# A change to a kernel

A Trainium2 kernel in Tile for eight cores. Each change is traced through the code before it is run; then its result is given, and at the end why.

## The inputs

From the reference program:

~~~python
D_MODEL = 1024
BATCH = 1
SEQ = 2048
DEPTH = 1
N_META = 16
MIX_WIDTH = 2 * D_MODEL
DN_HEAD_DIM = 128
DN_WIDTH = D_MODEL
DN_HEADS = DN_WIDTH // DN_HEAD_DIM
DN_CONV = 4
CHUNK = 64
SC_WIDTH = MIX_WIDTH - DN_WIDTH
SC_CONV = 3
EPS = 1e-6
SPLITS = (
    3 * DN_WIDTH,
    4 * DN_WIDTH,
    4 * DN_WIDTH + DN_HEADS,
    4 * DN_WIDTH + 2 * DN_HEADS,
    4 * DN_WIDTH + 2 * DN_HEADS + SC_WIDTH,
    4 * DN_WIDTH + 2 * DN_HEADS + 2 * SC_WIDTH,
    4 * DN_WIDTH + 2 * DN_HEADS + 3 * SC_WIDTH,
)
IN_COLS = 4 * DN_WIDTH + 2 * DN_HEADS + 4 * SC_WIDTH
kernel_name = "hymba_gdn_shortconv_hybrid"
_drawn_inputs = setup_float32
def setup_float32(seed: int = 0) -> dict:
    key = jax.random.key(0)
    ks = jax.random.split(key, 12)
    x = jax.random.normal(ks[0], (BATCH, SEQ, D_MODEL), jnp.float32)
    meta_tokens = jax.random.normal(ks[1], (N_META, D_MODEL), jnp.float32)
    norm_g = 1.0 + 0.02 * jax.random.normal(ks[2], (DEPTH, D_MODEL), jnp.float32)
    w_in = jax.random.normal(ks[3], (DEPTH, D_MODEL, IN_COLS), jnp.float32) * (D_MODEL ** -0.5)
    dn_conv_w = jax.random.normal(ks[4], (DEPTH, DN_CONV, 3 * DN_WIDTH), jnp.float32) * (DN_CONV ** -0.5)
    dn_A_log = jnp.log(jax.random.uniform(ks[5], (DEPTH, DN_HEADS), jnp.float32, 1.0, 16.0))
    dt = jnp.exp(jax.random.uniform(ks[6], (DEPTH, DN_HEADS), jnp.float32, np.log(1e-3), np.log(1e-1)))
    dn_dt_bias = dt + jnp.log(-jnp.expm1(-dt))
    dn_out_g = 1.0 + 0.02 * jax.random.normal(ks[7], (DEPTH, DN_HEAD_DIM), jnp.float32)
    sc_conv_w = jax.random.normal(ks[8], (DEPTH, SC_CONV, SC_WIDTH), jnp.float32) * (SC_CONV ** -0.5)
    w_out = jax.random.normal(ks[9], (DEPTH, MIX_WIDTH, D_MODEL), jnp.float32) * (MIX_WIDTH ** -0.5)
    final_g = 1.0 + 0.02 * jax.random.normal(ks[10], (D_MODEL,), jnp.float32)
    return {"x": x, "meta_tokens": meta_tokens, "norm_g": norm_g, "w_in": w_in,
            "dn_conv_w": dn_conv_w, "dn_A_log": dn_A_log, "dn_dt_bias": dn_dt_bias,
            "dn_out_g": dn_out_g, "sc_conv_w": sc_conv_w, "w_out": w_out, "final_g": final_g}
def setup_float32(seed=0):
    import zlib
    import numpy as np
    out = dict(_drawn_inputs(seed))
    spreads = {}
    factors = {'meta_tokens': 3.271, 'norm_g': 2.956, 'dn_out_g': 7.781, 'final_g': 2.921}
    for name, (base, spread) in spreads.items():
        noise = np.random.default_rng([zlib.crc32(name.encode()), seed]).standard_normal(out[name].shape)
        drawn = base * np.exp(spread * noise) if base else spread * noise
        out[name] = __import__('jax').numpy.asarray(drawn.astype(out[name].dtype))
    for name, factor in factors.items():
        out[name] = (out[name] * factor).astype(out[name].dtype)
    return out
def setup_inputs():
    return {k: jnp.asarray(v).astype(jnp.bfloat16) for k, v in setup_float32(0).items()}
~~~

## The kernel

This version passes the check below. Parts that the changes do not touch are left out, as marked.

~~~python
import numpy as np
import ml_dtypes
import concourse.bass as bass
from concourse import mybir
BF = mybir.dt.bfloat16
F32 = mybir.dt.float32
ALU = mybir.AluOpType
ACTF = mybir.ActivationFunctionType
GROUP = [list(range(8))]
D = 1024
NM = 16
NT = 17
POS = NT * 128
EPS = 1e-6
LEVELS = (2, 4, 8, 16, 32, 64)
NEG = -1e30
def input_shard_spec():
    return {}
def _consts():
    i = np.arange(128)
    ident = np.eye(128, dtype=np.float32)
    cum = (i[:, None] <= i[None, :]).astype(np.float32)
# ... lines 23 to 31 left out
class Sched:
    def __init__(self):
        self.t = 0.0
        self.eng = {"A": 0.0, "D": 0.0, "P": 0.0, "X": 0.0}
        self.ev = {}
        self.chains = []
    def add(self, prio, gen):
        self.chains.append([prio, 0.0, None, gen])
    def run(self):
        while self.chains:
# ... lines 42 to 56 left out
            except StopIteration:
                self.chains = [d for d in self.chains if d is not c]
                continue
            if r[0] == "wait":
                c[2] = r[1]
            elif r[0] == "sig":
# ... lines 63 to 69 left out
            else:
# ... lines 71 to 78 left out
                c[1] = now + 0.1 if r[1] else self.t
                for e, d in (r[2] if len(r) > 2 else ()):
                    self.eng[e] = max(self.eng[e], self.t) + d
def kernel(tc, ins, outs):
    nc = tc.nc
    out = outs[0]
    V, S, P, T = nc.vector, nc.scalar, nc.gpsimd, nc.tensor
    x, w_in, w_out = ins["x"], ins["w_in"], ins["w_out"]
    pid = nc.partition_id()
    cbf, cf32 = _consts()
    cbf_d = nc.inline_tensor(cbf, name="cbf")
    cf32_d = nc.inline_tensor(cf32, name="cf32")
    def after(inst, dep):
        tc.add_manual_dep(inst.ins, dep.ins.name,
                          mybir.DependencyInfo(mybir.DependencyClass.Sync, mybir.DependencyReason.DATA), reason="order")
    with (
        tc.sbuf_pool(name="big", bufs=1) as big,
        tc.sbuf_pool(name="work", bufs=2) as work,
        tc.psum_pool(name="ps", bufs=1) as ps,
    ):
        xo = big.tile([128, 2, D], BF, name="xo")
        nc.sync.dma_start(out=xo[:, 0, :], in_=x[0, bass.ds(pid * 128, 128), :])
        C = big.tile([128, cbf.shape[1]], BF, name="C")
        nc.scalar.dma_start(out=C[:, 0:512], in_=cbf_d[:, 0:512])
        pr = big.tile([24, 128], BF, name="pr")
        nc.scalar.dma_start(out=pr[0:8, :], in_=ins["norm_g"][0].rearrange("(k p) -> k p", p=128))
        nc.sync.dma_start(out=xo[:, 1, :], in_=x[0, bass.ds(pid * 128 + 1024, 128), :])
        ident = C[:, 0:128]
        strict = C[:, 128:256]
        incl = C[:, 256:384]
        m1t = C[:, 384:512]
        levm = {b: C[:, 512 + 128 * n:640 + 128 * n] for n, b in enumerate(LEVELS[:-1])}
        xm = big.tile([NM, D], BF, name="xm", tag="mixc1")
        nc.scalar.dma_start(out=xm[:], in_=ins["meta_tokens"][:, :])
        wv = w_in[0].rearrange("(k p) c -> p k c", p=128)
        wqkv = big.tile([128, 3, 8, 128], BF, name="wqkv", tag="wqkv")
        for s in (2, 1, 0):
            nc.sync.dma_start(out=wqkv[:, s], in_=wv[:, :, bass.ds(pid * 128 + s * 1024, 128)])
        cw = ins["dn_conv_w"]
        for j in range(4):
            nc.sync.dma_start(
                out=pr[8 + 3 * j:11 + 3 * j, :],
                in_=cw[0, j].rearrange("(s c) -> s c", s=3)[:, bass.ds(pid * 128, 128)],
            )
        nc.sync.dma_start(out=pr[20:23, :], in_=ins["sc_conv_w"][0, :, bass.ds(pid * 128, 128)])
        nc.sync.dma_start(out=pr[23:24, :], in_=ins["dn_out_g"][:, :])
        hd = big.tile([128, 2], BF, name="hd")
        nc.sync.dma_start(out=hd[:, 0:1], in_=ins["dn_A_log"][0:1, bass.ds(pid, 1)].to_broadcast([128, 1]))
        nc.sync.dma_start(out=hd[:, 1:2], in_=ins["dn_dt_bias"][0:1, bass.ds(pid, 1)].to_broadcast([128, 1]))
        onesf = big.tile([128, 128], F32, name="onesf")
        ones1 = big.tile([128, 1], BF, name="ones1")
        V.memset(ones1[:], 1.0)
        mhalf = big.tile([128, 4], F32, name="mhalf")
        V.memset(mhalf[:], -0.5)
        eb = big.tile([128, 1], F32, name="eb")
        V.memset(eb[:], EPS)
        hm = big.tile([128, 8, 128], BF, name="hm", tag="hm")
        V.memset(hm[:], 0.0)
        V.memset(onesf[:], 1.0)
        hmine = [big.tile([128, 8, 128], BF, name=f"hmine{i}", tag=f"hmine{i}") for i in range(2)]
        hx = [big.tile([128, 8, 8, 128], BF, name=f"hx{i}", tag=f"hx{i}") for i in range(2)]
        def rsq(a):
            p, n = a.shape
            P.tensor_scalar(a, a, EPS, None, ALU.add)
            P.tensor_tensor(a, a, mhalf[0:p, 0:n], ALU.pow)
        def stats(src, n):
            ss = work.tile([128, 1], F32, name="ss", bufs=3)
            xs = work.tile([128, D], BF, name="xs", tag="xs", bufs=3)
            S.activation(xs[:n], src, ACTF.Square, scale=1.0 / 32, accum_out=ss[:n])
            rsq(ss[:n])
            return xs, ss
        def scaled(src, n, st):
            xs, ss = st
            V.tensor_scalar(xs[:n], src, ss[:n], None, ALU.mult)
            return xs
        ms = tc.manual_schedule(engines={mybir.EngineType.PE, mybir.EngineType.DVE, mybir.EngineType.Pool})
        ms.__enter__()
        BT = ("mm", "mm", "dA", "dA", "dB", "dB")
        bank_n = [0]
        def bank(shape, name):
            tag = BT[bank_n[0] % 6]
            bank_n[0] += 1
            return ps.tile(shape, F32, name=name, tag=tag, bufs=2)
        def transp(xs, n, k0, k1):
            pt = bank([128, 4, 128], "pt")
            for k in range(k0, k1):
                T.matmul(pt[:, k - k0, 0:n], lhsT=xs[:n, k * 128:(k + 1) * 128],
                         rhs=ident[0:n, 0:n], start=True, stop=True)
            return pt
        st0 = stats(xo[:, 0, :], 128)
        st1 = stats(xo[:, 1, :], 128)
        xs0 = scaled(xo[:, 0, :], 128, st0)
        pp = ps.tile([128, 24], F32, name="pp", tag="s", bufs=1)
        T.matmul(pp[:, 0:8], lhsT=pr[0:8, :], rhs=ident[0:8, 0:8], start=True, stop=True)
        gT = big.tile([128, 8], F32, name="gT")
        V.tensor_copy(gT[:], pp[:, 0:8])
        PIECES = ((0, 0, 2), (0, 2, 5), (0, 5, 8), (1, 0, 4), (1, 4, 8))
        bc = []
        xss = {0: xs0}
        with tc.collective(replica_groups=GROUP, shared_outs=[hx[0][:], hx[1][:]], sems=len(PIECES)) as cc:
            for n, (i, k0, k1) in enumerate(PIECES):
                if i not in xss:
                    xss[i] = scaled(xo[:, i, :], 128, st1)
                pt = transp(xss[i], 128, k0, k1)
                V.tensor_tensor(hmine[i][:, k0:k1, :], pt[:, 0:k1 - k0, :],
                                gT[:, k0:k1].unsqueeze(2).to_broadcast([128, k1 - k0, 128]), ALU.mult)
                cc.remote_dma_broadcast_einops(
                    hx[i][:, :, k0:k1, :].rearrange("p r k t -> p r (k t)"),
                    hmine[i][:, k0:k1, :].rearrange("p k t -> p (k t)"),
                    remote_sem=cc.sems[n], repeat="R p c -> S p R c")
                bc.append(cc.last_trigger)
            for n, (i, k0, k1) in enumerate(PIECES):
                cc.wait_inc(cc.sems[n], 16, acquire=[hx[i][:, :, k0:k1, :]])
        prT = big.tile([128, 24], F32, name="prT")
        dog = prT[:, 23:24]
        hdf = big.tile([128, 2], F32, name="hdf")
        na = big.tile([128, 1], F32, name="na")
        def meta():
            pp = ps.tile([128, 24], F32, name="pp2", tag="s", bufs=1)
            T.matmul(pp[:], lhsT=pr[:], rhs=ident[0:24, 0:24], start=True, stop=True)
            V.tensor_copy(prT[:, 8:20], pp[:, 8:20])
            V.tensor_scalar(prT[:, 20:23], pp[:, 20:23], 0.5, None, ALU.mult)
            V.tensor_copy(prT[:, 23:24], pp[:, 23:24])
            V.tensor_copy(hdf[:], hd[:])
            S.activation(na[:], hdf[:, 0:1], ACTF.Exp)
            V.tensor_scalar(na[:], na[:], -1.0, None, ALU.mult)
            xs = scaled(xm[:], NM, stats(xm[:], NM))
            pt = ps.tile([128, 8, NM], F32, name="ptm", tag="s", bufs=1)
            for k in range(8):
                T.matmul(pt[:, k, :], lhsT=xs[:NM, k * 128:(k + 1) * 128], rhs=ident[0:NM, 0:NM], start=True, stop=True)
            V.tensor_tensor(hm[:, :, 112:128], pt[:], gT[:].unsqueeze(2).to_broadcast([128, 8, NM]), ALU.mult)
        def late(o, i_, n=2):
            after(nc.sync.dma_start(out=o, in_=i_), bc[n])
        wab = big.tile([128, 8, 16], BF, name="wab")
        late(wab[:], wv[:, :, 4096:4112], 1)
        wab1 = big.tile([128, 8, 2], BF, name="wab1")
        late(wab1[:, :, 0:1], wv[:, :, bass.ds(pid + 4096, 1)])
        late(wab1[:, :, 1:2], wv[:, :, bass.ds(pid + 4104, 1)])
        cum = big.tile([128, 128], F32, name="cum")
        late(cum[:], cf32_d[:, :])
        wz = big.tile([128, 8, 128], BF, name="wz")
        late(wz[:], wv[:, :, bass.ds(pid * 128 + 3072, 128)], 4)
        wsc = big.tile([128, 4, 8, 128], BF, name="wsc")
        for s in (1, 2, 0, 3):
            late(wsc[:, s], wv[:, :, bass.ds(pid * 128 + 4112 + s * 1024, 128)], 4)
        late(C[:, 512:], cbf_d[:, 512:], 4)
        wo = big.tile([128, 16, D], BF, name="wo")
        wov = w_out[0].rearrange("(k p) c -> p k c", p=128)
        for n in (2, 3, 0, 1):
            late(wo[:, 4 * n:4 * n + 4, :], wov[:, 4 * n:4 * n + 4, :], 4)
        fg = big.tile([128, D], BF, name="fg")
        late(fg[:], ins["final_g"][:].unsqueeze(0).to_broadcast([128, D]), 4)
        qk = big.tile([128, 2, POS], BF, name="qk")
        vT = big.tile([128, POS], BF, name="vT")
        P.memset(qk[:, :, 0:112], 0.0)
        P.memset(vT[:, 0:112], 0.0)
        pre = [big.tile([128, 3 + NM + 2048], BF, name=f"pre{s}", tag=f"pre{s}") for s in range(3)]
        for s in range(3):
            P.memset(pre[s][:, 0:3], 0.0)
        abm = big.tile([128, 8, 2, 2], F32, name="abm")
        sp = big.tile([128, 2, NT], F32, name="sp")
        abr = big.tile([128, 8, 2, 2], F32, name="abr")
        abz = big.tile([128, 2], F32, name="abz")
        def exchange(dst, src):
            with tc.collective(replica_groups=GROUP, shared_outs=[dst], sems=1) as cc:
                cc.remote_dma_broadcast_einops(dst, src, remote_sem=cc.sems[0], rearrange="R p S c -> S p R c")
                cc.wait_inc(cc.sems[0], 16, acquire=[dst])
        def gates_ab():
            pab = ps.tile([128, 3, 16], F32, name="pab", tag="s", bufs=1)
            for i in range(2):
                for k in range(8):
                    T.matmul(pab[:, i, :], lhsT=hmine[i][:, k, :], rhs=wab[:, k, :], start=(k == 0), stop=(k == 7))
            for k in range(8):
                T.matmul(pab[:, 2, 0:2], lhsT=hm[:, k, :], rhs=wab1[:, k, :], start=(k == 0), stop=(k == 7))
            V.tensor_copy(abm[:].rearrange("p s i h -> p i h s"), pab[:, 0:2, :].rearrange("p i (h s) -> p i h s", h=2))
            V.tensor_copy(abz[:], pab[:, 2, 0:2])
            exchange(abr[:].rearrange("p r i h -> p r (i h)"), abm[:].rearrange("p s i h -> p s (i h)"))
        G = big.tile([128, 2, NT], F32, name="G")
        g = big.tile([128, NT], F32, name="g")
        def gates_g():
            for h, sc, bi in ((0, 1.0, hdf[:, 1:2]), (1, -1.0, 0.0)):
                S.activation(sp[:, h, 0:1], abz[:, h:h + 1], ACTF.Softplus, scale=sc, bias=bi)
                S.activation(sp[:, h, 1:17].rearrange("p (i r) -> p r i", i=2), abr[:, :, :, h], ACTF.Softplus, scale=sc, bias=bi)
            V.tensor_scalar(g[:], sp[:, 0, :], na[:], None, ALU.mult)
        def gates_cum():
            pg = ps.tile([128, 2, NT], F32, name="pg", tag="s", bufs=1)
            T.matmul(pg[:, 0, :], lhsT=cum[:], rhs=g[:], start=True, stop=True)
            T.matmul(pg[:, 1, :], lhsT=onesf[:], rhs=g[:], start=True, stop=True)
            V.tensor_copy(G[:], pg[:])
        pss = ps.tile([128, 2, NT], F32, name="pss", tag="o", bufs=1)
        zs = big.tile([128, 2048], BF, name="zs")
        def rhs_of(wi, k):
            w = wi - 1
            return hx[w // 2][:, 4 * (w % 2):4 * (w % 2) + 4, k, :]
        def gproj(w, wi, dst_ps):
            for k in range(8):
                rhs = hm[:, k, 112:128] if wi == 0 else rhs_of(wi, k)
                T.matmul(dst_ps, lhsT=w[:, k, :], rhs=rhs, start=(k == 0), stop=(k == 7))
                if wi:
                    yield (0.263, ())
            if wi == 0:
                yield (0.2, ())
        def drain(gen):
            for _ in gen:
                pass
        def span(wi):
            return (0, NM) if wi == 0 else (NM + 512 * (wi - 1), 512)
        taps = lambda s: [prT[:, 8 + 3 * j + s:9 + 3 * j + s] for j in range(4)]
        lag = []
        def conv(wi, s, pm):
            t0, n = span(wi)
            S.copy(pre[s][:, 3 + t0:3 + t0 + n], pm[:, 0:n])
            cv = work.tile([128, 512], BF, name="cv", tag="cv", bufs=5)
            tp = taps(s)
            S.activation(cv[:, 0:n], pm[:, 0:n], ACTF.Copy, scale=tp[3])
            if wi:
                c0 = work.tile([128, 512], BF, name="c0", tag="cv", bufs=5)
                P.tensor_tensor(c0[:, 0:n], pre[s][:, t0:t0 + n], tp[0].to_broadcast([128, n]), ALU.mult)
            def tap(j):
                V.scalar_tensor_tensor(cv[:, 0:n], pre[s][:, t0 + j:t0 + j + n], tp[j], cv[:, 0:n], ALU.mult, ALU.add)
            def fin():
                if wi:
                    V.tensor_tensor(cv[:, 0:n], cv[:, 0:n], c0[:, 0:n], ALU.add)
                else:
                    tap(0)
                dst = (qk[:, s, :] if s < 2 else vT[:])[:, 112 + t0:112 + t0 + n]
                S.activation(dst, cv[:, 0:n], ACTF.Silu)
                if s == 0:
                    pend.append(squares(wi))
            lag.append([lambda: tap(2), lambda: tap(1), fin])
            step_conv()
        def step_conv():
            for one in list(lag):
                one.pop(0)()
                if not one:
                    lag.remove(one)
        def squares(wi):
            t0, n = span(wi)
            lo, hi = (0, 128) if wi == 0 else (112 + t0, 112 + t0 + n)
            sqk = work.tile([128, 2, 512], BF, name="sqk", tag="xs", bufs=3)
            V.tensor_tensor(sqk[:, :, 0:hi - lo], qk[:, :, lo:hi], qk[:, :, lo:hi], ALU.mult)
            return sqk, lo, hi
        def ssq(args):
            sqk, lo, hi = args
            for c in range(lo // 128, hi // 128):
                for s in range(2):
                    T.matmul(pss[:, s, c:c + 1], lhsT=sqk[:, s, c * 128 - lo:(c + 1) * 128 - lo], rhs=ones1[:],
                             start=True, stop=True)
        def z_window(wi):
            pz = bank([128, 512], "pz")
            drain(gproj(wz, wi, pz[:]))
            S.activation(zs[:, 512 * (wi - 1):512 * wi], pz[:], ACTF.Silu)
        pend = []
        pms = {}
        for n, (i, k0, k1) in enumerate(PIECES[:3]):
            if n == 2:
                meta()
                pm0 = ps.tile([128, 3, 16], F32, name="pm0", tag="s", bufs=1)
                for s in (2, 1, 0):
                    drain(gproj(wqkv[:, s], 0, pm0[:, s, :]))
# ... lines 339 to 341 left out
                        pms[wi, s] = bank([128, 512], "pm")
                    for k in range(k0, k1):
                        T.matmul(pms[wi, s][:], lhsT=wqkv[:, s, k, :], rhs=rhs_of(wi, k), start=(k == 0), stop=(k == 7))
        for s in (2, 1, 0):
            conv(0, s, pm0[:, s, :])
        for wi in (1, 2):
            for s in (2, 1, 0):
                conv(wi, s, pms[wi, s])
        gates_ab()
        for wi in (3, 4):
            for s in (2, 1, 0):
                pm = bank([128, 512], "pm")
                drain(gproj(wqkv[:, s], wi, pm[:]))
                conv(wi, s, pm)
            if wi == 3:
                gates_g()
            else:
                step_conv()
                step_conv()
            z_window(2 * wi - 5)
            if wi == 3:
                for _ in range(2):
                    ssq(pend.pop(0))
                gates_cum()
            else:
                ssq(pend.pop(0))
                ssq(pend.pop(0))
            z_window(2 * wi - 4)
        mixc = [big.tile([128, 8, 128], BF, name=f"mixc{i}", tag=f"mixc{i}") for i in range(2)]
        mixall = big.tile([128, 3, 8, 128], BF, name="mixall", tag="wqkv")
        mixd = [mixall[:, 0], mixall[:, 1]]
        mixcr = [big.tile([128, 8, 128], BF, name=f"mixcr{i}", tag=f"hmine{i}") for i in range(2)]
        mixdr = [big.tile([128, 8, 128], BF, name="mixdr0", tag="hm")[:], mixall[:, 2]]
        fin = [big.tile([128, 8, D], BF, name=f"fin{i}", tag=f"hx{i}") for i in range(2)]
        hf = [big.tile([128, D], F32, name=f"hf{i}", tag=f"pre{i + 1}") for i in range(2)]
        ch = big.tile([128, 2 + NM + 2048], BF, name="ch", tag="pre0")
        def fbank(name):
            return ps.tile([128, 512], F32, name=name, tag="mm", bufs=2)
        def mixc_at(wi):
            w = wi - 1
            return mixc[w // 2][:, 4 * (w % 2):4 * (w % 2) + 4, :].rearrange("p s t -> p (s t)")
        def sc_chain():
            P.memset(ch[:, 0:2], 0.0)
            for wi in range(5):
                t0, n = span(wi)
                pc = fbank("pc")
                yield from gproj(wsc[:, 1], wi, pc[:, 0:n])
                scc = work.tile([128, 512], BF, name="scc", tag="cv", bufs=5)
                S.copy(scc[:, 0:n], pc[:, 0:n])
                ph = fbank("ph")
                yield from gproj(wsc[:, 2], wi, ph[:, 0:n])
                V.tensor_tensor(ch[:, 2 + t0:2 + t0 + n], ph[:, 0:n], scc[:, 0:n], ALU.mult)
                if wi == 0:
                    continue
                y = work.tile([128, 512], BF, name="y", tag="cv", bufs=5)
# ... lines 397 to 404 left out
            for wi in range(1, 5):
                pz = fbank("pzz")
                yield from gproj(wsc[:, 3], wi, pz[:])
                th = work.tile([128, 512], BF, name="th", bufs=1)
# ... lines 409 to 423 left out
        def out_half(mr, s, q):
            pw = fbank("pw")
            for r in range(8):
                T.matmul(pw[:], lhsT=mr[:, r, :], rhs=wo[:, s * 8 + r, q * 512:(q + 1) * 512],
                         start=(r == 0), stop=(r == 7))
                yield (0.263, ())
            return pw
        def out_chain():
            for i in range(2):
                yield ("wait", f"osc{i}")
                yield ("wait", f"mixd{i}")
                yield (0, [("X", 3.0)])
                h = hf[i]
# ... lines 437 to 440 left out
                ss = work.tile([128, 1], F32, name="ss", bufs=3)
                of = work.tile([128, D], BF, name="of", tag="xs", bufs=3)
# ... lines 443 to 447 left out
                with tc.collective(replica_groups=GROUP, shared_outs=[fin[i][:]], sems=1) as cc:
                    cc.remote_dma_broadcast_einops(fin[i][:], of[:], remote_sem=cc.sems[0], repeat="R p c -> S p R c")
                    cc.wait_inc(cc.sems[0], 16, acquire=[fin[i][:]])
                nc.sync.dma_start(out=out[0, i * 1024:(i + 1) * 1024, :].rearrange("(r p) c -> p r c", p=128), in_=fin[i][:])
                yield (0, (), [("D", 1.2)])
        gd = {}
        def gates_chain():
            def sm(name, shape=(128, NT)):
                gd[name] = big.tile(list(shape), F32, name=name)
                return gd[name]
            lnr = sm("lnr", (128, 2, NT))
            yield (0, [("X", 2.5)])
            while pend:
                ssq(pend.pop(0))
            S.activation(lnr[:], pss[:], ACTF.Ln, bias=eb[:])
            Gc, Gt = G[:, 0, :], G[:, 1, :]
            e = sm("e", (128, 2, NT))
            ehl = gd["ehl"] = big.tile([128, 2, 2, NT], BF, name="ehl")
            b1 = sm("b1")
            gb = sm("gb")
            V.tensor_tensor(gb[:], Gc, sp[:, 1, :], ALU.subtract)
            V.scalar_tensor_tensor(e[:, 1, :], lnr[:, 1, :], -0.5, gb[:], ALU.mult, ALU.add)
            V.scalar_tensor_tensor(b1[:], lnr[:, 1, :], -0.5, Gc, ALU.mult, ALU.subtract)
            V.scalar_tensor_tensor(e[:, 0, :], lnr[:, 0, :], -0.5, Gc, ALU.mult, ALU.add)
            V.tensor_scalar(e[:, 0, :], e[:, 0, :], -0.5 * float(np.log(128.0)), None, ALU.add)
            V.tensor_copy(ehl[:, 0], e[:])
            V.tensor_tensor(ehl[:, 1], e[:], ehl[:, 0], ALU.subtract)
            yield (0.2, [("A", 1.6), ("D", 0.9)])
            yield ("sig", "gates")
            tmp = sm("tmp")
            V.tensor_tensor(tmp[:], Gt, b1[:], ALU.add)
            s2 = sm("s2")
            S.activation(s2[:], e[:, 1, :], ACTF.Exp)
            V.tensor_scalar(s2[:], s2[:], -1.0, None, ALU.mult)
            skd = sm("skd")
            S.activation(skd[:], tmp[:], ACTF.Exp)
            beta = sm("beta")
            S.activation(beta[:], sp[:, 1, :], ACTF.Exp, scale=-1.0)
            gl = sm("gl")
            S.activation(gl[:], Gt, ACTF.Exp)
            yield (0, (), [("A", 0.4)])
        yfull = {}
        for b in LEVELS:
            for par in range(2):
                yt = big.tile([128, 4, 128], BF, name=f"yf{b}_{par}")
                P.memset(yt[:], 0.0)
                yfull[b, par] = yt
        Sf = big.tile([128, 128], F32, name="Sf")
        V.memset(Sf[:], 0.0)
        class Grp:
            def __init__(self, gi, cs):
                self.gi, self.cs, self.n = gi, cs, len(cs)
                self.np = 0
            def t(self, name):
                return name if self.n > 1 else name + "_0"
            @property
            def b(self):
                return 2 if self.n > 1 else 1
            @property
            def b3(self):
                return 3 if self.n > 1 else 1
            @property
            def b4(self):
                return 4 if self.n > 1 else 1
            def ps(self, shape, name):
                if self.n > 1:
                    return ps.tile(shape, F32, name=name, tag="dA" if self.gi % 2 else "dB", bufs=2)
                self.np += 1
                return ps.tile(shape, F32, name=name, tag="so"[self.np % 2], bufs=1)
        def chain(G_):
            cs, n, dp = G_.cs, G_.n, G_.ps
            p0, p1, W = cs[0] * 128, (cs[-1] + 1) * 128, n * 128
            f = n / 4
            yield ("wait", "gates")
            ehl, b1, skd, s2, beta = gd["ehl"], gd["b1"], gd["skd"], gd["s2"], gd["beta"]
            pe1 = dp([128, 4, 128], "pe1")
# ... lines 524 to 529 left out
            D1 = work.tile([128, n, 128], BF, name="D1", tag=G_.t("D1"), bufs=G_.b)
# ... lines 531 to 538 left out
            F = work.tile([128, W], BF, name="F", tag=G_.t("F"), bufs=G_.b3)
# ... lines 540 to 543 left out
            nT = work.tile([128, n, 128], BF, name="nT", tag=G_.t("nT"), bufs=G_.b)
            kq = work.tile([128, n, 2, 128], BF, name="kq", tag=G_.t("kq"), bufs=G_.b4)
            T.matmul(pe2[:, 0:n, :], lhsT=ident, rhs=incl.unsqueeze(1).to_broadcast([128, n, 128]), start=False, stop=True,
                     skip_group_check=True)
            D2 = work.tile([128, n, 128], BF, name="D2", tag=G_.t("D2"), bufs=G_.b)
# ... lines 549 to 562 left out
            def mask(b, eng):
                nTb[b] = work.tile([128, n, 128], BF, name="nTb", tag=G_.t("nTb"), bufs=6 if n > 1 else 3)
                eng.tensor_tensor(nTb[b][:], nT[:], levm[b].unsqueeze(1).to_broadcast([128, n, 128]), ALU.mult)
            XX = work.tile([128, 2, n, 128], BF, name="XX", tag=G_.t("XX"), bufs=G_.b)
# ... lines 567 to 575 left out
            vn = work.tile([128, n, 2, 128], BF, name="vn", tag=G_.t("vn"), bufs=G_.b)
            for h in range(0, n, 2):
# ... lines 578 to 587 left out
                yield (0.26, (), [("A", 0.5), ("D", 0.7)])
            yield ("wait", f"init{G_.gi}")
            px = dp([128, 4, 128], "px")
            for m in range(n):
# ... lines 592 to 595 left out
            for b in LEVELS:
# ... lines 597 to 599 left out
                Y = yfull[b, G_.gi % 2]
# ... lines 601 to 607 left out
                else:
                    yield ("wait", f"m{G_.gi}_{b}")
                    for m in range(n):
                        T.matmul(py[:, m, :], lhsT=nTb[b][:, m, :], rhs=vX[:, 0, m, :, 0, :], start=True, stop=True)
# ... lines 612 to 619 left out
                if b == 64:
                    V.tensor_tensor(vX[:, 1, 0:n, 0, 1, :], pz[:, 1, 0:n, :], vX[:, 1, 0:n, 0, 1, :], ALU.add)
                    yield (0.14 * f, [("D", 0.34)])
                    break
                for m in range(n):
                    T.matmul(pz[:, 0, m, :], lhsT=XX[:, 1, m, :], rhs=vY[:, m, :, 0, :], start=True, stop=True)
                a = XX[:]
                both = bass.AP(a.tensor, a.offset, [a.ap[0], [n * 128 + b, 2], [2 * b, n * nb], [1, b]])
                src = pz[:, :, 0:n, :].rearrange("p s c (m b) -> p s (c m) b", b=b)
                V.tensor_tensor(both, src, both, ALU.add)
                yield (0.28 * f, [("D", 0.6)])
            uw = work.tile([128, n, 2, 128], BF, name="uw", tag=G_.t("uw"), bufs=G_.b3)
            at = work.tile([128, n, 128], BF, name="at", tag=G_.t("at"), bufs=G_.b3)
            qe = work.tile([128, n, 128], BF, name="qe", tag=G_.t("qe"), bufs=G_.b3)
            for h in range(0, n, 2):
                m2 = min(2, n - h)
                pu = dp([128, 2, 256], "pu")
                for m in range(h, h + m2):
                    T.matmul(pu[:, m - h, :], lhsT=XX[:, 1, m, :], rhs=vn[:, m, :, :], start=True, stop=True)
                S.copy(uw[:, h:h + m2, :, :], pu[:, 0:m2, :].rearrange("p c (s d) -> p c s d", s=2))
                yield (0.26, [("A", 0.48)] if h or n == 1 else (), [] if h else [("A", 0.48)])
            for h in range(0, n, 2):
                m2 = min(2, n - h)
                pa = dp([128, 2, 256], "pa")
                for m in range(h, h + m2):
                    T.matmul(pa[:, m - h, :], lhsT=uw[:, m, 1, :], rhs=kq[:, m, :, :], start=True, stop=True)
                S.copy(at[:, h:h + m2, :], pa[:, 0:m2, 0:128])
                V.tensor_tensor(qe[:, h:h + m2, :], pa[:, 0:m2, 128:256],
                                qd[:, h * 128:(h + m2) * 128].rearrange("p (c d) -> p c d", d=128), ALU.add)
                yield (0.26, [("A", 0.34)], [("D", 0.34)])
            G_.kq, G_.uw, G_.at, G_.qe = kq, uw, at, qe
            yield ("sig", f"uw{G_.gi}")
        Sbs = {}
        def scan_chain(groups):
            pS4 = None
            for G_ in groups:
                yield ("wait", f"uw{G_.gi}")
                gl = gd["gl"]
                if pS4 is None:
                    pS4 = ps.tile([128, 4, 128], F32, name="pS4", tag="s", bufs=1)
                for m, c in enumerate(G_.cs):
                    if c < NT - 1:
                        pS = pS4[:, c % 4, :]
                        T.matmul(pS, lhsT=G_.kq[:, m, 0, :], rhs=G_.uw[:, m, 0, :], start=True, stop=(c == 0))
                        if c > 0:
                            T.matmul(pS, lhsT=G_.at[:, m, :], rhs=Sbs[c][:], start=False, stop=True)
                        Sb = work.tile([128, 128], BF, name="Sb", bufs=8)
                        V.scalar_tensor_tensor(Sb[:], Sf[:], gl[:, c:c + 1], pS, ALU.mult, ALU.add)
                        V.scalar_tensor_tensor(Sf[:], Sf[:], gl[:, c:c + 1], pS, ALU.mult, ALU.add)
                        Sbs[c + 1] = Sb
                        yield (0.13, [("D", 0.27)], [("D", 0.27)])
                    if c % 2 == 1:
                        yield ("sig", f"S{c}")
        def o_chain(groups):
            for G_ in groups:
                if G_.gi == 0:
                    continue
                for m0 in (0, 2):
                    c0 = G_.cs[m0]
                    yield ("wait", f"S{c0}")
                    po = ps.tile([128, 2, 128], F32, name="po", tag="o", bufs=1)
                    for j in range(2):
                        m = m0 + j
                        T.matmul(po[:, j, :], lhsT=G_.kq[:, m, 1, :], rhs=G_.uw[:, m, 0, :], start=True, stop=False)
                        T.matmul(po[:, j, :], lhsT=G_.qe[:, m, :], rhs=Sbs[c0 + j][:], start=False, stop=True)
                    so = work.tile([128, 2], F32, name="so")
                    og = work.tile([128, 2, 128], BF, name="og", bufs=3)
                    for j in range(2):
                        S.activation(og[:, j, :], po[:, j, :], ACTF.Square, scale=float(128 ** -0.5), accum_out=so[:, j:j + 1])
                    yield (0.26, [("A", 0.5)])
                    rsq(so[:])
                    yield (0, [("P", 0.8)])
                    og = work.tile([128, 2, 128], BF, name="og", bufs=3)
                    for j in range(2):
                        S.activation(og[:, j, :], po[:, j, :], ACTF.Copy, scale=so[:, j:j + 1])
                    yield (0, [("A", 0.32)])
                    pot = ps.tile([128, 2, 128], F32, name="pot", tag="o", bufs=1)
                    for j in range(2):
                        T.matmul(pot[:, j, :], lhsT=og[:, j, :], rhs=ident, start=True, stop=True)
                    i, s0 = (c0 - 1) // 8, (c0 - 1) % 8
                    V.scalar_tensor_tensor(mixd[i][:, s0:s0 + 2, :], pot[:], dog,
                                           zs[:, (c0 - 1) * 128:(c0 + 1) * 128].rearrange("p (c t) -> p c t", t=128),
                                           ALU.mult, ALU.mult)
                    yield (0.13, [("D", 0.35)])
                    if s0 == 6:
                        exchange(mixdr[i], mixd[i])
                        yield ("sig", f"mixd{i}")
        g0 = Grp(0, [0])
        gs = [Grp(1 + i, list(range(1 + 4 * i, 5 + 4 * i))) for i in range(4)]
        def chain2(a, b):
            yield from chain(a)
            yield from chain(b)
        sched = Sched()
        sched.add(0, gates_chain())
        sched.add(1, scan_chain([g0] + gs))
        sched.add(2, o_chain([g0] + gs))
        sched.add(3, chain2(gs[0], gs[2]))
        sched.add(4, chain2(gs[1], gs[3]))
        sched.add(3.5, chain(g0))
        sched.add(5, out_chain())
        sched.add(6, sc_chain())
        sched.run()
        ms.__exit__(None, None, None)
~~~

## The check

Each version is built for the chip and then run in the instruction-level simulator with its race detector on. The run must end, and the outputs must be finite and agree with the reference within bounds. A version can fail by a data race, a semaphore race, a deadlock, NaN or inf, wrong values, a read of memory that it has not written, or a refusal by the build. The simulator fills memory that was never written with NaN and refuses most reads of bytes that still belong to an earlier tile. Tile gives a tile its slot at its first write; tiles of one tag take their slots in the order in which the code first writes them, while other ready work may be reordered; a deadlock over slots is found when the kernel is built. The race detector takes semaphore waits and drains, with what follows from them, as order. Queue order serves between TensorE's matmuls and transposes, except in the row-tile case below; on another engine it does not order a compute instruction's write after an earlier compute instruction's read, whatever the distance. It also counts as data races, when nothing orders them, two engines on one PSUM bank and 32-partition quadrant, reads included; two matmuls from different row tiles of one tiling mode into one bank and quadrant; and two Pool instructions in which different Q7 cores both read or both write the same 16 partitions, the cores being counted from each operand's start partition. A wait on an engine's compute instruction covers its earlier compute instructions. Most reads of SBUF or PSUM bytes last written under another tensor's name are refused, padding included.

## Change 1, to the kernel above

~~~diff
--- before.py
+++ after.py
@@ -112,7 +112,10 @@
         nc.scalar.dma_start(out=xm[:], in_=ins["meta_tokens"][:, :])
         wv = w_in[0].rearrange("(k p) c -> p k c", p=128)
         wqkv = big.tile([128, 3, 8, 128], BF, name="wqkv", tag="wqkv")
+        wab = big.tile([128, 8, 16], BF, name="wab")
         for s in (2, 1, 0):
+            if s == 0:
+                nc.sync.dma_start(out=wab[:], in_=wv[:, :, 4096:4112])
             nc.sync.dma_start(out=wqkv[:, s], in_=wv[:, :, bass.ds(pid * 128 + s * 1024, 128)])
         cw = ins["dn_conv_w"]
         for j in range(4):
@@ -123,8 +126,8 @@
         nc.sync.dma_start(out=pr[20:23, :], in_=ins["sc_conv_w"][0, :, bass.ds(pid * 128, 128)])
         nc.sync.dma_start(out=pr[23:24, :], in_=ins["dn_out_g"][:, :])
         hd = big.tile([128, 2], BF, name="hd")
-        nc.sync.dma_start(out=hd[:, 0:1], in_=ins["dn_A_log"][0:1, bass.ds(pid, 1)].to_broadcast([128, 1]))
-        nc.sync.dma_start(out=hd[:, 1:2], in_=ins["dn_dt_bias"][0:1, bass.ds(pid, 1)].to_broadcast([128, 1]))
+        nc.scalar.dma_start(out=hd[:, 0:1], in_=ins["dn_A_log"][0:1, bass.ds(pid, 1)].to_broadcast([128, 1]))
+        nc.scalar.dma_start(out=hd[:, 1:2], in_=ins["dn_dt_bias"][0:1, bass.ds(pid, 1)].to_broadcast([128, 1]))
         onesf = big.tile([128, 128], F32, name="onesf")
         ones1 = big.tile([128, 1], BF, name="ones1")
         V.memset(ones1[:], 1.0)
@@ -151,7 +154,7 @@
             xs, ss = st
             V.tensor_scalar(xs[:n], src, ss[:n], None, ALU.mult)
             return xs
-        ms = tc.manual_schedule(engines={mybir.EngineType.PE, mybir.EngineType.DVE, mybir.EngineType.Pool})
+        ms = tc.manual_schedule(engines={mybir.EngineType.PE, mybir.EngineType.DVE, mybir.EngineType.Pool, mybir.EngineType.Activation})
         ms.__enter__()
         BT = ("mm", "mm", "dA", "dA", "dB", "dB")
         bank_n = [0]
@@ -165,14 +168,27 @@
                 T.matmul(pt[:, k - k0, 0:n], lhsT=xs[:n, k * 128:(k + 1) * 128],
                          rhs=ident[0:n, 0:n], start=True, stop=True)
             return pt
+        hdf = big.tile([128, 2], F32, name="hdf")
+        na = big.tile([128, 1], F32, name="na")
         st0 = stats(xo[:, 0, :], 128)
         st1 = stats(xo[:, 1, :], 128)
+        stm = stats(xm[:], NM)
+        V.tensor_copy(hdf[:], hd[:])
+        S.activation(na[:], hdf[:, 0:1], ACTF.Exp)
+        V.tensor_scalar(na[:], na[:], -1.0, None, ALU.mult)
         xs0 = scaled(xo[:, 0, :], 128, st0)
         pp = ps.tile([128, 24], F32, name="pp", tag="s", bufs=1)
         T.matmul(pp[:, 0:8], lhsT=pr[0:8, :], rhs=ident[0:8, 0:8], start=True, stop=True)
         gT = big.tile([128, 8], F32, name="gT")
         V.tensor_copy(gT[:], pp[:, 0:8])
         PIECES = ((0, 0, 2), (0, 2, 5), (0, 5, 8), (1, 0, 4), (1, 4, 8))
+        abm = big.tile([128, 8, 3, 2], F32, name="abm")
+        abr = big.tile([128, 8, 3, 2], F32, name="abr")
+        sp = big.tile([128, 2, NT], F32, name="sp")
+        def exchange(dst, src):
+            with tc.collective(replica_groups=GROUP, shared_outs=[dst], sems=1) as cc:
+                cc.remote_dma_broadcast_einops(dst, src, remote_sem=cc.sems[0], rearrange="R p S c -> S p R c")
+                cc.wait_inc(cc.sems[0], 16, acquire=[dst])
         bc = []
         xss = {0: xs0}
         with tc.collective(replica_groups=GROUP, shared_outs=[hx[0][:], hx[1][:]], sems=len(PIECES)) as cc:
@@ -191,29 +207,25 @@
                 cc.wait_inc(cc.sems[n], 16, acquire=[hx[i][:, :, k0:k1, :]])
         prT = big.tile([128, 24], F32, name="prT")
         dog = prT[:, 23:24]
-        hdf = big.tile([128, 2], F32, name="hdf")
-        na = big.tile([128, 1], F32, name="na")
-        def meta():
+        xs = scaled(xm[:], NM, stm)
+        pt = ps.tile([128, 8, NM], F32, name="ptm", tag="s", bufs=1)
+        for k in range(8):
+            T.matmul(pt[:, k, :], lhsT=xs[:NM, k * 128:(k + 1) * 128], rhs=ident[0:NM, 0:NM], start=True, stop=True)
+        V.tensor_tensor(hm[:, :, 112:128], pt[:], gT[:].unsqueeze(2).to_broadcast([128, 8, NM]), ALU.mult)
+        pab = ps.tile([128, 3, 16], F32, name="pab", tag="o", bufs=1)
+        for i in range(3):
+            for k in range(8):
+                T.matmul(pab[:, i, :], lhsT=hmine[i][:, k, :] if i < 2 else hm[:, k, :], rhs=wab[:, k, :], start=(k == 0), stop=(k == 7))
+        V.tensor_copy(abm[:].rearrange("p s i h -> p i h s"), pab[:].rearrange("p i (h s) -> p i h s", h=2))
+        exchange(abr[:].rearrange("p r i h -> p r (i h)"), abm[:].rearrange("p s i h -> p s (i h)"))
+        def params():
             pp = ps.tile([128, 24], F32, name="pp2", tag="s", bufs=1)
             T.matmul(pp[:], lhsT=pr[:], rhs=ident[0:24, 0:24], start=True, stop=True)
             V.tensor_copy(prT[:, 8:20], pp[:, 8:20])
             V.tensor_scalar(prT[:, 20:23], pp[:, 20:23], 0.5, None, ALU.mult)
             V.tensor_copy(prT[:, 23:24], pp[:, 23:24])
-            V.tensor_copy(hdf[:], hd[:])
-            S.activation(na[:], hdf[:, 0:1], ACTF.Exp)
-            V.tensor_scalar(na[:], na[:], -1.0, None, ALU.mult)
-            xs = scaled(xm[:], NM, stats(xm[:], NM))
-            pt = ps.tile([128, 8, NM], F32, name="ptm", tag="s", bufs=1)
-            for k in range(8):
-                T.matmul(pt[:, k, :], lhsT=xs[:NM, k * 128:(k + 1) * 128], rhs=ident[0:NM, 0:NM], start=True, stop=True)
-            V.tensor_tensor(hm[:, :, 112:128], pt[:], gT[:].unsqueeze(2).to_broadcast([128, 8, NM]), ALU.mult)
         def late(o, i_, n=2):
             after(nc.sync.dma_start(out=o, in_=i_), bc[n])
-        wab = big.tile([128, 8, 16], BF, name="wab")
-        late(wab[:], wv[:, :, 4096:4112], 1)
-        wab1 = big.tile([128, 8, 2], BF, name="wab1")
-        late(wab1[:, :, 0:1], wv[:, :, bass.ds(pid + 4096, 1)])
-        late(wab1[:, :, 1:2], wv[:, :, bass.ds(pid + 4104, 1)])
         cum = big.tile([128, 128], F32, name="cum")
         late(cum[:], cf32_d[:, :])
         wz = big.tile([128, 8, 128], BF, name="wz")
@@ -235,30 +247,12 @@
         pre = [big.tile([128, 3 + NM + 2048], BF, name=f"pre{s}", tag=f"pre{s}") for s in range(3)]
         for s in range(3):
             P.memset(pre[s][:, 0:3], 0.0)
-        abm = big.tile([128, 8, 2, 2], F32, name="abm")
-        sp = big.tile([128, 2, NT], F32, name="sp")
-        abr = big.tile([128, 8, 2, 2], F32, name="abr")
-        abz = big.tile([128, 2], F32, name="abz")
-        def exchange(dst, src):
-            with tc.collective(replica_groups=GROUP, shared_outs=[dst], sems=1) as cc:
-                cc.remote_dma_broadcast_einops(dst, src, remote_sem=cc.sems[0], rearrange="R p S c -> S p R c")
-                cc.wait_inc(cc.sems[0], 16, acquire=[dst])
-        def gates_ab():
-            pab = ps.tile([128, 3, 16], F32, name="pab", tag="s", bufs=1)
-            for i in range(2):
-                for k in range(8):
-                    T.matmul(pab[:, i, :], lhsT=hmine[i][:, k, :], rhs=wab[:, k, :], start=(k == 0), stop=(k == 7))
-            for k in range(8):
-                T.matmul(pab[:, 2, 0:2], lhsT=hm[:, k, :], rhs=wab1[:, k, :], start=(k == 0), stop=(k == 7))
-            V.tensor_copy(abm[:].rearrange("p s i h -> p i h s"), pab[:, 0:2, :].rearrange("p i (h s) -> p i h s", h=2))
-            V.tensor_copy(abz[:], pab[:, 2, 0:2])
-            exchange(abr[:].rearrange("p r i h -> p r (i h)"), abm[:].rearrange("p s i h -> p s (i h)"))
         G = big.tile([128, 2, NT], F32, name="G")
         g = big.tile([128, NT], F32, name="g")
         def gates_g():
             for h, sc, bi in ((0, 1.0, hdf[:, 1:2]), (1, -1.0, 0.0)):
-                S.activation(sp[:, h, 0:1], abz[:, h:h + 1], ACTF.Softplus, scale=sc, bias=bi)
-                S.activation(sp[:, h, 1:17].rearrange("p (i r) -> p r i", i=2), abr[:, :, :, h], ACTF.Softplus, scale=sc, bias=bi)
+                S.activation(sp[:, h, 0:1], abr[:, 0, 2, h:h + 1], ACTF.Softplus, scale=sc, bias=bi)
+                S.activation(sp[:, h, 1:17].rearrange("p (i r) -> p r i", i=2), abr[:, :, 0:2, h], ACTF.Softplus, scale=sc, bias=bi)
             V.tensor_scalar(g[:], sp[:, 0, :], na[:], None, ALU.mult)
         def gates_cum():
             pg = ps.tile([128, 2, NT], F32, name="pg", tag="s", bufs=1)
@@ -332,7 +326,7 @@
         pms = {}
         for n, (i, k0, k1) in enumerate(PIECES[:3]):
             if n == 2:
-                meta()
+                params()
                 pm0 = ps.tile([128, 3, 16], F32, name="pm0", tag="s", bufs=1)
                 for s in (2, 1, 0):
                     drain(gproj(wqkv[:, s], 0, pm0[:, s, :]))
@@ -342,20 +336,18 @@
                         pms[wi, s] = bank([128, 512], "pm")
                     for k in range(k0, k1):
                         T.matmul(pms[wi, s][:], lhsT=wqkv[:, s, k, :], rhs=rhs_of(wi, k), start=(k == 0), stop=(k == 7))
+        gates_g()
         for s in (2, 1, 0):
             conv(0, s, pm0[:, s, :])
         for wi in (1, 2):
             for s in (2, 1, 0):
                 conv(wi, s, pms[wi, s])
-        gates_ab()
         for wi in (3, 4):
             for s in (2, 1, 0):
                 pm = bank([128, 512], "pm")
                 drain(gproj(wqkv[:, s], wi, pm[:]))
                 conv(wi, s, pm)
-            if wi == 3:
-                gates_g()
-            else:
+            if wi == 4:
                 step_conv()
                 step_conv()
             z_window(2 * wi - 5)
@@ -651,15 +643,12 @@
             yield ("sig", f"uw{G_.gi}")
         Sbs = {}
         def scan_chain(groups):
-            pS4 = None
             for G_ in groups:
                 yield ("wait", f"uw{G_.gi}")
                 gl = gd["gl"]
-                if pS4 is None:
-                    pS4 = ps.tile([128, 4, 128], F32, name="pS4", tag="s", bufs=1)
                 for m, c in enumerate(G_.cs):
                     if c < NT - 1:
-                        pS = pS4[:, c % 4, :]
+                        pS = ps.tile([128, 128], F32, name="pS", tag="so"[c % 2] if c > 8 else "s", bufs=1)[:]
                         T.matmul(pS, lhsT=G_.kq[:, m, 0, :], rhs=G_.uw[:, m, 0, :], start=True, stop=(c == 0))
                         if c > 0:
                             T.matmul(pS, lhsT=G_.at[:, m, :], rhs=Sbs[c][:], start=False, stop=True)
@@ -668,42 +657,38 @@
                         V.scalar_tensor_tensor(Sf[:], Sf[:], gl[:, c:c + 1], pS, ALU.mult, ALU.add)
                         Sbs[c + 1] = Sb
                         yield (0.13, [("D", 0.27)], [("D", 0.27)])
-                    if c % 2 == 1:
-                        yield ("sig", f"S{c}")
-        def o_chain(groups):
-            for G_ in groups:
-                if G_.gi == 0:
-                    continue
-                for m0 in (0, 2):
-                    c0 = G_.cs[m0]
-                    yield ("wait", f"S{c0}")
-                    po = ps.tile([128, 2, 128], F32, name="po", tag="o", bufs=1)
-                    for j in range(2):
-                        m = m0 + j
-                        T.matmul(po[:, j, :], lhsT=G_.kq[:, m, 1, :], rhs=G_.uw[:, m, 0, :], start=True, stop=False)
-                        T.matmul(po[:, j, :], lhsT=G_.qe[:, m, :], rhs=Sbs[c0 + j][:], start=False, stop=True)
-                    so = work.tile([128, 2], F32, name="so")
-                    og = work.tile([128, 2, 128], BF, name="og", bufs=3)
-                    for j in range(2):
-                        S.activation(og[:, j, :], po[:, j, :], ACTF.Square, scale=float(128 ** -0.5), accum_out=so[:, j:j + 1])
-                    yield (0.26, [("A", 0.5)])
-                    rsq(so[:])
-                    yield (0, [("P", 0.8)])
-                    og = work.tile([128, 2, 128], BF, name="og", bufs=3)
-                    for j in range(2):
-                        S.activation(og[:, j, :], po[:, j, :], ACTF.Copy, scale=so[:, j:j + 1])
-                    yield (0, [("A", 0.32)])
-                    pot = ps.tile([128, 2, 128], F32, name="pot", tag="o", bufs=1)
-                    for j in range(2):
-                        T.matmul(pot[:, j, :], lhsT=og[:, j, :], rhs=ident, start=True, stop=True)
-                    i, s0 = (c0 - 1) // 8, (c0 - 1) % 8
-                    V.scalar_tensor_tensor(mixd[i][:, s0:s0 + 2, :], pot[:], dog,
-                                           zs[:, (c0 - 1) * 128:(c0 + 1) * 128].rearrange("p (c t) -> p c t", t=128),
-                                           ALU.mult, ALU.mult)
-                    yield (0.13, [("D", 0.35)])
-                    if s0 == 6:
-                        exchange(mixdr[i], mixd[i])
-                        yield ("sig", f"mixd{i}")
+                    yield ("sig", f"S{c}")
+        def o_unit(G_, m0, w, tag, bufs):
+            c0 = G_.cs[m0]
+            yield ("wait", f"S{c0 + w - 2}")
+            po = ps.tile([128, 4, 128], F32, name="po", tag=tag, bufs=bufs)
+            for j in range(w):
+                m = m0 + j
+                T.matmul(po[:, j, :], lhsT=G_.kq[:, m, 1, :], rhs=G_.uw[:, m, 0, :], start=True, stop=False)
+                T.matmul(po[:, j, :], lhsT=G_.qe[:, m, :], rhs=Sbs[c0 + j][:], start=False, stop=True)
+            so = work.tile([128, 2], F32, name="so", bufs=4)
+            og = work.tile([128, 2, 128], BF, name="og", bufs=3)
+            for j in range(w):
+                S.activation(og[:, j, :], po[:, j, :], ACTF.Square, scale=float(128 ** -0.5), accum_out=so[:, j:j + 1])
+            yield (0.13 * w, [("A", 0.25 * w)])
+            rsq(so[:, 0:w])
+            yield (0, [("P", 0.8)])
+            for j in range(w):
+                S.activation(og[:, j, :], po[:, j, :], ACTF.Copy, scale=so[:, j:j + 1])
+            yield (0, [("A", 0.25 * w)])
+            for j in range(w):
+                T.matmul(po[:, 2 + j, :], lhsT=og[:, j, :], rhs=ident, start=True, stop=True)
+            i, s0 = (c0 - 1) // 8, (c0 - 1) % 8
+            V.scalar_tensor_tensor(mixd[i][:, s0:s0 + w, :], po[:, 2:2 + w, :], dog,
+                                   zs[:, (c0 - 1) * 128:(c0 - 1 + w) * 128].rearrange("p (c t) -> p c t", t=128),
+                                   ALU.mult, ALU.mult)
+            yield (0.07 * w, [("D", 0.2 * w)])
+            if s0 + w == 8:
+                exchange(mixdr[i], mixd[i])
+                yield ("sig", f"mixd{i}")
+        def seq(*chains):
+            for one in chains:
+                yield from one
         g0 = Grp(0, [0])
         gs = [Grp(1 + i, list(range(1 + 4 * i, 5 + 4 * i))) for i in range(4)]
         def chain2(a, b):
@@ -712,7 +697,9 @@
         sched = Sched()
         sched.add(0, gates_chain())
         sched.add(1, scan_chain([g0] + gs))
-        sched.add(2, o_chain([g0] + gs))
+        sched.add(2, seq(*(o_unit(o, m0, 2, "o", 1) for o in gs[0:2] for m0 in (0, 2))))
+        for m0, w, gi in ((0, 2, 2), (2, 2, 2), (0, 2, 3), (2, 1, 3), (3, 1, 3)):
+            sched.add(2.1, o_unit(gs[gi], m0, w, "dA" if gi == 2 else "dB", 2))
         sched.add(3, chain2(gs[0], gs[2]))
         sched.add(4, chain2(gs[1], gs[3]))
         sched.add(3.5, chain(g0))
~~~

### Trace

1. Hunks in order.
   - `wab` loads early on the sync queue; the `hd` loads move to the scalar queue.
   - Activation joins the manually ordered engines.
   - `stm`, `hdf` and `na` move up.
   - `abm`/`abr` become [128, 8, 3, 2], and `exchange` moves up.
   - `meta()` is split: the meta norm and `ptm` (tag "s") run early, as do `pab` (tag "o") and the gate exchange; `params()` keeps `pp2`.
   - `wab1`, `abz` and `gates_ab` go; `gates_g` moves before the first `conv`.
   - `pS4` becomes one `pS` per chunk, tag "s", alternating "s"/"o" for c > 8.
   - `o_chain` becomes `o_unit` with one [128, 4, 128] `po`: a sequence on "o" for `gs[0:2]`, two units on "dA", three on "dB". `so` has 4 bufs, `og` 3.

2. Does early `hdf` have a writer? `V.tensor_copy(hdf[:], hd[:])` reads both columns, which the two scalar-queue DMAs write. `na` is written by `Exp`, then scaled on V. Tile tracks these edges, so a changed queue changes no order of data. Closed.

3. Is tag "xs" (3 slots) enough? `st0`, `st1` and `stm` take exactly three. `of` and `sqk` come later, after the transposes are written in code. `ss` also has three. The Pool calls in `rsq` touch a [p, 1] SBUF column and `mhalf`, which has 4 columns. No slot is asked for before its earlier owner's last use is written.

4. Does the third gate entry carry the right value? `pab[:, 2, :]` is `hm[:, k, :]` (128 columns, zeros in 0..111) times `wab` (16 columns), so all 128 x 16 outputs exist. The copy gives `abm[p, s, i, h]` for i = 0..2, and the exchange sends row s to core s. Meta tokens are equal on every core, so `abr[:, 0, 2, h]` on core s is head s's meta gate, and column 4096 + 8h + s is the one `wab1` took. Shapes: (i h) is 6 on both sides. `abr[:, :, 0:2, h]` is [128, 8, 2], matching `p r i`. Values agree.

5. PSUM tag "s": `pp`, `ptm`, `pp2`, `pm0`, `pg`, group 0's tiles, `pS`. `pm0` is read by `conv(0, ...)` before `pg` is first written. Tag "o": `pab` is read by the V copy before `ssq` writes `pss`; `pss` is read by `Ln` before "gates" is signalled; group 0 follows. Each owner's last access is written before the next owner's first.

6. Does fixed Activation order close a cycle in the front part? `gates_g` makes Activation wait for the gate exchange, whose senders need PE, V and Pool work written earlier. `pms` fills six banks of "mm", "dA" and "dB", and `conv` drains them in code order before `pm` of window 3. Code order is a valid order there, so no loop appears.

7. Inside `o_unit`: `po[:, j, :]` pairs run start then accumulate, and each closes before the next start clears the bank's bits. The PSUM page of the Trainium skill says `first_mm` clears bits and not data, so `po[:, 0:2]` survives the transposes into `po[:, 2 + j]`. Copy of j = 1 and the transpose of j = 0 share a bank; Tile serializes two engines on one bank within a tensor, and the copies are written first. `og` is overwritten in place by tracked writes. No race there.

8. Are the state tiles ready? For c0 = 1, w = 2, `S{c0 + w - 2}` is S1, and `Sbs[2]` is set at c = 1. For c0 = 15, w = 1 it is S14, and `Sbs[15]` is set at c = 14. For c0 = 16 it is S15, with `Sbs[16]` set at c = 15. `Sb` has 8 slots. Correct.

9. Tag "o" between `pS` and the sequence: c = 9 takes "so"[1] = "o" with one slot. The unit with c0 = 7 must have its V read written before that. It opens after S7, while c = 9 waits for `uw3`, and group 3 starts only after group 1 ends and walks six levels. The distance is long, though the exact schedule depends on left-out lines of `run`. Likely clear, not proven.

10. Tag "dA" for `gs[2]`: two units, two slots, and its chain is over by then. Fits.

11. Tag "dB" for `gs[3]`: three units, two slots. c0 = 13 opens after S13, c0 = 15 after S14, c0 = 16 after S15. These are separate `sched.add(2.1, ...)` chains, so nothing makes the third wait for the first. Is the first closed by S15? The scan yields `(0.13, [("D", 0.27)], [("D", 0.27)])`, with `now + 0.1`: about 0.5 to 0.6 a chunk, so S13 to S15 is near 1.2. Unit 13 must pass 0.26 PE and 0.5 A, 0.8 P, then 0.5 A, each with 0.1: about 2.36 before its transposes and V read are written.

12. So the third `po` would be first written by PE while unit 13's transposes `po[:, 2 + j, :]` and its V read are still to come. PE is held in code order. The third unit's matmul waits for the slot of unit 13's tile; that tile is released after its V read; that read needs transposes queued behind the waiting matmul on PE. This is a cycle the build would find.

13. Could load stretch the scan past 2.36? V work of `sc_chain` and `out_chain` (a `("D", 1.2)` entry) can delay each chunk, and parts of `run` are left out. So the overlap is strongly suggested, not certain. `so` with 4 slots holds three open units; `og` with 3 holds them unless unit 11 is also open, a weaker version of the same risk.

14. Weighing: data, shapes, bank use and values close. The one open place is the third "dB" unit. By the printed durations it opens before the first closes, which forecasts a slot deadlock at build. If the emitted order kept unit 13 ahead, the version would pass, with `po` on tag "dB" as the riskiest access.

Verdict before the run: it deadlocks (chance of passing: 46 in 100).

### Result

The version deadlocked.

~~~text
concourse.bass_interp.DeadlockException: Deadlock detected!
Tile po_2066 (needed by I-2067, InstMatmult from kernel.py::667) is waiting for a slot of tag 'dB' of pool 'ps' (bufs=2); all of that tag's slots are held by po_2034, po_2056.
If the tiles on a line above must be live at the same time, raise bufs= for their tag or give some of them another tag.
Core 0, ins I-2068, InstMatmult from kernel.py::668 deadlocked waiting for instruction I-2067, InstMatmult from kernel.py::667 to start in instruction I-2068
Core 0, ins I-2071, InstActivation from kernel.py::672 deadlocked waiting for instruction I-2068, InstMatmult from kernel.py::668 to complete in instruction I-2071
Core 0, ins I-2076, InstMatmult from kernel.py::680 deadlocked waiting for instruction I-2068, InstMatmult from kernel.py::668 to start in instruction I-2076
Core 0, ins I-2077, InstMatmult from kernel.py::680 deadlocked waiting for instruction I-2076, InstMatmult from kernel.py::680 to start in instruction I-2077
Core 0, ins I-2078, InstTensorScalarPtr from kernel.py::682 deadlocked waiting for instruction I-2077, InstMatmult from kernel.py::680 to complete in instruction I-2078
Core 0, ins I-2078, InstTensorScalarPtr from kernel.py::682 deadlocked waiting for instruction I-2076, InstMatmult from kernel.py::680 to complete in instruction I-2078
Core 0, ins I-2079, InstTensorScalarPtr from kernel.py::145 deadlocked waiting for instruction I-2071, InstActivation from kernel.py::672 to complete in instruction I-2079
Core 0, ins I-2080, InstTensorTensor from kernel.py::146 deadlocked waiting for instruction I-2079, InstTensorScalarPtr from kernel.py::145 to complete in instruction I-2080
Core 0, ins I-2081, InstTensorScalarPtr from kernel.py::439 deadlocked waiting for instruction I-2078, InstTensorScalarPtr from kernel.py::682 to start in instruction I-2081
Core 0, ins I-2082, InstRemoteDMABroadcastHostgenTriggerAnt from kernels/tile
~~~

## Trying a fix

Step 12 found this: `po_2066`, first written by I-2067, is the third tag-"dB" unit; `po_2034` and `po_2056` hold both slots. The width-two transposes I-2076 and I-2077 queue behind I-2068 on PE. The three independent `sched.add(2.1, ...)` chains set it off; the message is cut afterwards.

~~~diff
--- before.py
+++ after.py
@@ -685,6 +685,11 @@
             yield (0.07 * w, [("D", 0.2 * w)])
             if s0 + w == 8:
+                if i == 1:
+                    for cd in (9, 11, 13, 15):
+                        yield ("wait", f"o{cd}")
                 exchange(mixdr[i], mixd[i])
                 yield ("sig", f"mixd{i}")
+            else:
+                yield ("sig", f"o{c0}")
         def seq(*chains):
             for one in chains:
@@ -699,6 +704,8 @@
         sched.add(1, scan_chain([g0] + gs))
         sched.add(2, seq(*(o_unit(o, m0, 2, "o", 1) for o in gs[0:2] for m0 in (0, 2))))
-        for m0, w, gi in ((0, 2, 2), (2, 2, 2), (0, 2, 3), (2, 1, 3), (3, 1, 3)):
-            sched.add(2.1, o_unit(gs[gi], m0, w, "dA" if gi == 2 else "dB", 2))
+        for m0 in (0, 2):
+            sched.add(2.1, o_unit(gs[2], m0, 2, "dA", 2))
+        sched.add(2.1, seq(o_unit(gs[3], 0, 2, "dB", 2), o_unit(gs[3], 3, 1, "dB", 2)))
+        sched.add(2.1, o_unit(gs[3], 2, 1, "dB", 2))
         sched.add(3, chain2(gs[0], gs[2]))
         sched.add(4, chain2(gs[1], gs[3]))
~~~

The unit at c0 = 16 now opens only after unit 13's V read is written, so "dB" has at most two open units. The added waits also keep the last exchange behind every write of `mixd[1]`. No tile or buffer grows, and `og` gains no open unit. The remaining risk is a later fault that the deadlock hid, or a changed order of the tail under the left-out lines of `run`. Chance of passing: 77 in 100.

The patched version passed the check.

The run confirms that the patched version passes the check; it was not run on a chip. The patch cures the fault, giving up the overlap of the c0 = 16 unit with unit 13. No run tested the waits before the last exchange alone, so whether they were needed is not shown. How many units hold an `og` slot at once rests on left-out lines of `run`; the pass shows only that three slots are enough in the order that was built.

## Why change 1 failed

The deciding rule comes from the check's description and the message: a tile takes its slot at its first write, and `tc.manual_schedule` keeps PE in the order written. A slot must therefore not depend on work written later on the engine that waits for it. Before the change `o_chain` ran the units one after another on tag "o", so each read of `pot` was written before the next `po`.

On a chip. The build stops while the instructions are being ordered, so no program exists and nothing reaches a chip.

The trace in hindsight. The trace's verdict was right, though its chance of 46 was close to even. Steps 11 and 12 decided it, and they hold. The sum of 2.36 recounts correctly (0.26 + 0.5 + 0.8 + 0.5 + three times 0.1).

Step 11's scan pace and step 13's doubt rested on left-out lines of `run`; the message settles that the overlap occurs. Step 9's doubt about tag "o", and step 13's about `og` with three slots, concern lines that the patched version keeps. Its pass closes them for the order that was built, not for every order.

Step 14 is wrong to call the third "dB" unit the one open place. The trace missed that in change 1 the c0 = 16 unit writes `exchange(mixdr[i], mixd[i])` with no wait for the separate chains that write the rest of `mixd[1]`. Had it been written before one of them, the exchange would have sent bytes that the unit had not yet produced. The build stopped before this could show, and the patch's added waits exclude it.

To carry over. When one sequential chain is split into separately scheduled units that share a PSUM tag under a manual engine order, count how many can be open at once against `bufs`, and check whether the read that frees a slot depends on work queued behind the matmul that wants it.
